# A change to a kernel

A Trainium2 kernel in raw Bass. Each change is traced through the code before it is run; then its result is given, and at the end why.

## The inputs

From the reference program:

~~~python
D_MODEL = 1024
BATCH = 1
SEQ = 1024
DEPTH = 2
DEC_BATCH = 8
DEC_SEQ = 1
PAST_LEN = 2048
PAGE_SIZE = 128
N_A = DEPTH // 2
N_B = DEPTH - N_A
GLA_HEADS = 4
GLA_DK = D_MODEL // 2 // GLA_HEADS
GLA_DV = (3 * D_MODEL // 4) // GLA_HEADS
GLA_QK = GLA_HEADS * GLA_DK
GLA_V = GLA_HEADS * GLA_DV
GLA_RANK = 16
GLA_TAU = 16.0
GLA_CHUNK = 64
HEAD_DIM = 64
DIL_KV_HEADS = 4
DIL_PAIRS = ((128, 1), (512, 4), (2048, 16))
N_GROUPS = len(DIL_PAIRS)
WIN_MAX = max(w for w, _ in DIL_PAIRS)
B_Q = N_GROUPS * DIL_KV_HEADS * HEAD_DIM
B_KV = DIL_KV_HEADS * HEAD_DIM
MEM_TOKENS = 256
MEM_HEADS = 4
MEM_Q = MEM_HEADS * HEAD_DIM
A_SPLITS = [GLA_QK, 2 * GLA_QK, 2 * GLA_QK + GLA_V, 2 * GLA_QK + 2 * GLA_V,
            2 * GLA_QK + 2 * GLA_V + GLA_RANK]
A_IN = 2 * GLA_QK + 2 * GLA_V + GLA_RANK + MEM_Q
A_OUT = GLA_V + MEM_Q
B_IN = B_Q + MEM_Q
B_OUT = B_KV + MEM_Q
D_FF = -(-8 * D_MODEL // (3 * 256)) * 256
ROPE_THETA = 10000.0
EPS = 1e-6
def setup_inputs(seed: int = 0) -> dict:
    key = jax.random.key(seed)
    ks = iter(jax.random.split(key, 32))
    def nrm(shape, scale):
        return jax.random.normal(next(ks), shape, jnp.float32) * scale
    def gain(shape):
        return 1.0 + nrm(shape, 0.05)
    win_rows = min(WIN_MAX, PAST_LEN)
    return {
        "x_prompt": nrm((BATCH, SEQ, D_MODEL), 1.0),
        "x_sample": nrm((DEC_BATCH, DEC_SEQ, D_MODEL), 1.0),
        "state_gla": nrm((N_A, DEC_BATCH, GLA_HEADS, GLA_DK, GLA_DV), 0.5),
        "cache_win_k": nrm((DEC_BATCH, win_rows, DIL_KV_HEADS, HEAD_DIM), 1.0),
        "cache_win_v": nrm((DEC_BATCH, win_rows, DIL_KV_HEADS, HEAD_DIM), 1.0),
        "cache_mem_k": nrm((DEPTH, DEC_BATCH, MEM_TOKENS, MEM_HEADS, HEAD_DIM), 1.0),
        "cache_mem_v": nrm((DEPTH, DEC_BATCH, MEM_TOKENS, MEM_HEADS, HEAD_DIM), 1.0),
        "mem_prompt": nrm((BATCH, MEM_TOKENS, D_MODEL), 1.0),
        "norm1": gain((DEPTH, D_MODEL)),
        "norm2": gain((DEPTH, D_MODEL)),
        "a_w_in": nrm((N_A, D_MODEL, A_IN), D_MODEL ** -0.5),
        "a_w_gate2": nrm((N_A, GLA_RANK, GLA_QK), GLA_RANK ** -0.5),
        "a_b_gate": nrm((N_A, GLA_QK), 0.1),
        "a_g_onorm": gain((N_A, GLA_DV)),
        "a_w_out": nrm((N_A, A_OUT, D_MODEL), A_OUT ** -0.5),
        "kv_norm": gain((D_MODEL,)),
        "w_kv": nrm((D_MODEL, 2 * B_KV), D_MODEL ** -0.5),
        "g_k": gain((HEAD_DIM,)),
        "b_w_in": nrm((N_B, D_MODEL, B_IN), D_MODEL ** -0.5),
        "b_g_q": gain((N_B, HEAD_DIM)),
        "b_w_out": nrm((N_B, B_OUT, D_MODEL), B_OUT ** -0.5),
        "mem_norm": gain((DEPTH, D_MODEL)),
        "w_mem_kv": nrm((DEPTH, D_MODEL, 2 * MEM_Q), D_MODEL ** -0.5),
        "g_mem_q": gain((DEPTH, HEAD_DIM)),
        "g_mem_k": gain((DEPTH, HEAD_DIM)),
        "w_ffn_gu": nrm((DEPTH, D_MODEL, 2 * D_FF), D_MODEL ** -0.5),
        "w_ffn_down": nrm((DEPTH, D_FF, D_MODEL), D_FF ** -0.5),
    }
def setup_inputs(seed=0):
    import zlib
    import numpy as np
    out = dict(_drawn_inputs(seed))
    spreads = {}
    factors = {'b_g_q': 8.0, 'g_mem_q': 8.0}
    for name, (base, spread) in spreads.items():
        noise = np.random.default_rng([zlib.crc32(name.encode()), seed]).standard_normal(out[name].shape)
        drawn = base * np.exp(spread * noise) if base else spread * noise
        out[name] = __import__('jax').numpy.asarray(drawn.astype(out[name].dtype))
    for name, factor in factors.items():
        out[name] = (out[name] * factor).astype(out[name].dtype)
    return out
~~~

## The kernel

This version passes the check below. Parts that the changes do not touch are left out, as marked.

~~~python
from contextlib import ExitStack
import numpy as np
import concourse.bass as bass
from concourse import mybir
F32 = mybir.dt.float32
F32R = mybir.dt.float32r
BF16 = mybir.dt.bfloat16
U8 = mybir.dt.uint8
ACT = mybir.ActivationFunctionType
ALU = mybir.AluOpType
AX = mybir.AxisListType
P = 128
D = 1024
KT = D // P
SEQ, NB = 1024, 8
T = SEQ + NB
CH = T // 3
NCH = 3
MEM = 256
HD = 64
# ... lines 21 to 26 left out
WSLOT = 3
NSTAGE = 5
NWIN = 129
GROUPS = ((P, 1), (512, 4), (2048, 16))
A_M, A_R, A_Q, A_K, A_V, A_G = range(0, 2), (2,), range(3, 7), range(7, 11), range(11, 17), range(17, 23)
NA_IN = 23
B_M, B_K, B_Q, B_V = range(0, 2), range(2, 4), range(4, 10), range(10, 12)
NB_IN = 12
NB_NORM = 30
# ... lines 36 to 45 left out
NG = 68
def chunk(c):
    return slice(c * CH, (c + 1) * CH)
# ... lines 49 to 53 left out
def last_added(order, c):
    return order.index((KT - 1 if c < NCH - 1 else KT - 2, c))
# ... lines 56 to 70 left out
def turned_pieces(rows, g, c):
    lo, n = c * CH, min(CH, SEQ - c * CH)
    out = []
    if g == 1:
        for nb in range(2):
            a, b = max(lo, 512 * nb), min(lo + n, 512 * nb + 512)
            if a < b:
                into = rows[:, 512 * nb:512 * nb + 512].rearrange("p (r m) -> p r m", r=4)[:, :, (a - 512 * nb) // 4:(b - 512 * nb) // 4]
                out.append((into, lambda v, a=a, b=b: v[:, a - lo:b - lo].rearrange("p (m r) -> p r m", r=4)))
    else:
        into = rows[:, 0:SEQ].rearrange("p (c m) -> p c m", c=8)[:, :, lo // 8:(lo + n) // 8]
        out.append((into, lambda v: v[:, 0:n].rearrange("p (m c) -> p c m", c=8)))
    if n < CH:
        out.append((rows[:, SEQ:T], lambda v: v[:, n:CH]))
    return out
def key_blocks(g, blk):
    before = {0: blk - 1 if blk >= 1 else None, 1: blk - 4 if blk >= 4 else None, 2: None}[g]
# ... lines 88 to 94 left out
def trunk_program(nc, x_d, mem_d, w_d, cst_d, lvl_d, tri_d, gain_d, gate2_d, rope_d, state_d,
# ... lines 96 to 98 left out
    with ctx:
# ... lines 100 to 105 left out
        ROW = T * 4
# ... lines 107 to 115 left out
        O_C = O_H + KT * ROW
        cst = at("cst", [P, NCST], O_C)
        ident, ones, head_ones = cst[:, 0:128], cst[:, 128:256], cst[:, 256:384]
        swap = cst[:, 384:512]
        smp_col = cst[:, 512:520]
        smp_head = cst[:, 520:776].rearrange("p (t m) -> p t m", t=2)
        gain = at("gain", [P, NG], O_C + 4128)
# ... lines 123 to 125 left out
        turn_in = at("turn_in", [P, 2, CH], O_C + 15360)
        zero = at("zero", [P, 1], O_C + 18112)
        O_L = O_C + 18144
# ... lines 129 to 166 left out
        rope = at("rope", [P, 2, T], O_L + 8 * ROW)
# ... lines 168 to 217 left out
        banks = [bank(i) for i in range(8)]
# ... lines 219 to 229 left out
        s_xt, s_hi, s_lo = sem("normed"), sem("hi_made"), sem("split")
        s_mm = sem("products")
        s_ev = sem("evacuated")
# ... lines 233 to 252 left out
        s_rope, s_rsw, s_rc, s_rs_ = (sem("rope_" + n) for n in ("landed", "swapped", "cos", "sin_and_sum"))
# ... lines 254 to 268 left out
        NORM_A1, NORM_A2, NORM_KV, NORM_B2 = (1 + 3 * i for i in range(4))
# ... lines 270 to 283 left out
        STEPS_A, STEPS_B, STEPS_AO = steps_of(NA_IN), steps_of(NB_IN), tiles_by_chunk(5)
# ... lines 285 to 296 left out
        def place_b(t, c):
            if (t, c) in STAGED:
                return stage[:, STAGED.index((t, c)) % NSTAGE]
            return dest_b(t)[0][:, chunk(c)]
        HEAD_B = [(place_b(t, c), dest_b(t)[1], c) for t, c in STEPS_B[:NB_NORM]]
        ROPE_B = [i for i, (t, c) in enumerate(STEPS_B[:NB_NORM]) if t not in B_M]
        ROPE_STAGED = [ROPE_B.index(STEPS_B.index(tc)) for tc in STAGED]
        HN_B = 10
        def rope_done(i):
            return HN_B + ROPE_B[i] + 1
        def ropes_before(n):
            return sum(1 for i in ROPE_B if i < n)
# ... lines 309 to 317 left out
        EV_KV = 8 + 3 * NA_IN
        EV_END = EV_KV + 3 * NB_IN
# ... lines 320 to 323 left out
        def own_columns(turned):
            return bass.AP(turned.tensor, turned.offset, [[512, P], [40, 4], [4, 2], [1, 4]])
# ... lines 326 to 340 left out
        def norm_half(n, half):
            return 2 * n + half
# ... lines 343 to 349 left out
        def _(sp):
# ... lines 351 to 372 left out
            def gates_in(hh):
                half = slice(HD * (hh % 2), HD * (hh % 2) + HD)
                rows = g_rows[hh // 3]
                sp.dma_start(rows[:, 0], g_spill[:, hh]).then_inc(s_gland, 16)
                sp.dma_start(rows[half, 1], g_spill[half, 4 + hh // 2]).then_inc(s_gland, 16)
# ... lines 378 to 417 left out
        def _(pool):
# ... lines 419 to 452 left out
            def widened(wide, rows):
                for m in range(2):
                    v = wide[:]
                    nc.gpsimd.tensor_copy(bass.AP(v.tensor, v.offset + P * m + m, [[2 * P * H, P], [2 * P, H], [32, 4]]),
                                          rows[:, :, SEQ + 4 * m:SEQ + 4 * m + 4]).then_inc(s_prep, 1)
# ... lines 458 to 486 left out
            def scaled(t):
# ... lines 488 to 490 left out
                rows = w_raw[:, u % WSLOT].rearrange("p (k m) -> p k m", k=KT)
                nc.gpsimd.tensor_tensor(rows, rows, gain[:, g0:g0 + KT].unsqueeze(2).broadcast_to([P, KT, P]), ALU.mult).then_inc(s_wg, 1)
# ... lines 493 to 517 left out
        def _(pe):
# ... lines 519 to 533 left out
            def norm_sum(n, nk, width):
                pe.wait_ge(s_fold, n)
                if norm_before(n) is not None:
                    pe.wait_ge(s_xt, norm_half(norm_before(n), 1))
                if n in (NORM_A2 + 2, NORM_B2 + 2):
                    pe.wait_ge(s_tsq, 24 if n < NORM_B2 else 48)
                for k in range(nk):
                    src = sq[:, k, 0:width] if n < NORM_A2 or NORM_KV <= n < NORM_B2 else sq[:, ((n - 1) % NCH, SQ_LAST)[k], 0:width]
# ... lines 542 to 548 left out
            def mem_tile(t):
# ... lines 550 to 556 left out
                if t >= 6:
                    pe.wait_ge(s_ev, t - 5)
# ... lines 559 to 571 left out
            def mem_attention(L, mq, n):
                if n in MEM_AT[L]:
                    i = MEM_AT[L].index(n)
# ... lines 575 to 585 left out
                if n - 2 in MEM_AT[L]:
                    a = NBLK * L + MEM_AT[L].index(n - 2)
# ... lines 588 to 592 left out
                if n - 4 in MEM_AT[L]:
                    i = MEM_AT[L].index(n - 4)
# ... lines 595 to 605 left out
            def step_product(u0, ev0, norm, n, t, c, between=None):
# ... lines 607 to 609 left out
                if n < 9:
                    pe.wait_ge(s_lo, norm_half(norm + c, 0))
                    middle = s_lo, norm_half(norm + c, 1)
                pe.wait_ge(s_ev, ev0 + max(n - 2, 0))
# ... lines 614 to 627 left out
            for n, (t, c) in enumerate(STEPS_A):
# ... lines 629 to 632 left out
                if n in MEM_TURN:
                    i = MEM_TURN.index(n)
# ... lines 635 to 640 left out
                if 0 <= i < 6:
                    pe.wait_ge(s_ev, 8 + 3 * (A_V[i] + 1))
# ... lines 643 to 686 left out
            def level_scores(hh, l):
# ... lines 688 to 692 left out
                if n == 1:
                    pe.wait_ge(s_ev, 8 + 3 * NA_IN)
# ... lines 695 to 730 left out
            def outs_turned(hh, half):
                rows = slice(HD * (hh % 2), HD * (hh % 2) + HD)
# ... lines 733 to 736 left out
                for b in range(4):
                    mm = pe.matmul(banks[5 + 2 * half][rows, b * P:(b + 1) * P], o_tok[:, 4 * half + b, P:DV], ident, start=True, stop=True)
# ... lines 739 to 752 left out
            def sample_updates(r):
# ... lines 754 to 758 left out
                for m in range(2):
                    for j in range(4):
                        rows = slice(32 * j, 32 * j + 32)
                        bk = banks[j if r == H - 1 else 4 + j]
                        mm = pe.matmul(bk[:, m * DV:(m + 1) * DV], k_one[rows, r, m], v_one[rows, r * DV:(r + 1) * DV], start=True, stop=True)
# ... lines 764 to 773 left out
            pe.wait_ge(s_ev, 8 + 3 * NA_IN - 1)
# ... lines 775 to 840 left out
            def swiglu(L, norm, u0, next_norm):
                def step(j, first=False, last=False):
                    def at_(base, k):
                        return base if first else k * j + base
                    def gate_up(q, c):
# ... lines 846 to 849 left out
                        if first and q < 2:
                            if 3 * q + c < 5:
                                pe.wait_ge(s_res, 24 * L + (21, 22, 23, 20, 24)[3 * q + c])
                            pe.wait_ge(s_lo, norm_half(norm + c, 0))
                            middle = s_lo, norm_half(norm + c, 1)
# ... lines 855 to 877 left out
                                mm.then_inc(s_mm, 1)
                            else:
                                mm.then_inc(s_wused, 2)
                            if late and n == KT + 4:
                                norm_sum(next_norm, 2, CH)
                    if first:
                        for c in range(NCH):
                            gate_up(0, c)
                            gate_up(1, c)
                            if c == 0:
                                norm_sum(norm + 2, 2, CH)
                        steps = [(q, c) for q in range(2, 4) for c in range(NCH)]
                    else:
                        steps = [(q, c) for q in range(4) for c in range(NCH)]
                    late = last and next_norm is not None
                    for q, c in steps[:-1] if late else steps:
                        gate_up(q, c)
                    pe.wait_ge(s_wlo, at_(u0 + 6, 6))
                    down(0, late)
                    if late:
                        pe.wait_ge(s_down, at_(24 * JFF * L + 6, 24))
                        gate_up(3, NCH - 1)
                    down(1, late)
                    down(2, late)
                step(0, first=True)
                with pe.Fori(1, JFF - 1) as j:
                    step(j)
                step(JFF - 1, last=True)
            swiglu(0, NORM_A2, U_FFA, NORM_KV)
            for n, (t, c) in enumerate(STEPS_B):
                if n < 3:
                    pe.wait_ge(s_down, 24 * JFF - 5 + n)
                if n - 3 in ROPE_B:
                    pe.wait_ge(s_rc, ropes_before(n - 2))
                step_product(U_KV, EV_KV, NORM_KV, n, t, c)
                if n == 0:
                    pe.wait_ge(s_down, 24 * JFF - 2)
                    norm_sum(NORM_KV + 1, HK, CH)
                if n == 2:
# ... lines 917 to 928 stand in the diff
                    mem_samples(1, SMP_PE.index(n))
            pe.wait_ge(s_ev, EV_END)
            pe.wait_ge(s_tri, 1)
            pe.wait_ge(s_hn, rope_done(-1))
            pe.wait_ge(s_ptk, 4 * NBLK)
            def keys_of(g, par, pair, blk):
                return tokens_of(k_b[par, pair], 0, blk) if g == 0 else kp[par, g - 1, pair, blk * P:(blk + 1) * P]
            def maxima_scores(i, pair, g):
                if g > 0:
                    pe.wait_ge(s_kp, 2 * g)
                per = 4 if g == 2 else 2
                for b in range(NBLK // per):
                    if g == 2:
                        masks = [(0, tri[:, 4:5].broadcast_to([P, 4, P]))]
                        pairs = [(4 * b + m, 4 * b + m) for m in range(4)]
                    else:
                        pairs, masks = [], []
                        for m, blk in enumerate(range(2 * b, 2 * b + 2)):
                            kbs = [kb for kb, _ in key_blocks(g, blk)]
                            pairs += [(blk, kb) for kb in (kbs if len(kbs) == 2 else kbs * 2)]
                            masks.append((2 * m, tri[:, 1:3] if len(kbs) == 2 else tri[:, 2:3].broadcast_to([P, 2, P])))
                    for x in range(2):
                        if i + x >= 4:
                            pe.wait_ge(s_m1, i + x - 3)
                        for m, mask in masks:
                            pe.matmul(banks[(i + x) % 4][:, m * P:m * P + mask.shape[1] * P], tri[:, 0], mask, start=(m == 0), stop=False,
                                      skip_group_check=True)
                    for m, (blk, kb) in enumerate(pairs):
                        for x in range(2):
                            mm = pe.matmul(banks[(i + x) % 4][:, m * P:(m + 1) * P], q_b[halves_of[x], 2 * g + pair, blk * P:(blk + 1) * P],
                                           keys_of(g, halves_of[x], pair, kb), start=False, stop=(m == 3), skip_group_check=True)
                            if m == 3:
                                mm.then_inc(s_w1, 1)
                    i += 2
                return i
            def window_samples(part):
                if part == 0:
                    pe.wait_ge(s_wqb, 13)
                    pe.wait_ge(s_wkn, 3)
# ... lines 968 to 1105 left out
        def _(act):
            act.dma_start(mt[:, HK:KT], mem_d[:, HK:KT]).then_inc(s_mem[1], 16)
            act.dma_start(cst[:], cst_d).then_inc(s_cst, 16)
            act.dma_start(gain[:], gain_d).then_inc(s_gain, 16)
            nc.scalar.preload_act_table_set("natural_log_exp_and_others")
            def rstd_of(bank_, out, scale, log_sem, exp_sem, n):
                nc.scalar.activation(out, bank_, ACT.Ln, scale=scale, bias=EPS).then_inc(log_sem, 1)
                act.wait_ge(log_sem, n + 1)
                nc.scalar.activation(out, out, ACT.Exp, scale=-0.5).then_inc(exp_sem, 1)
# ... lines 1115 to 1122 left out
            def unit_hi(u):
# ... lines 1124 to 1126 left out
                nc.scalar.activation(w_hi[:, u % WSLOT], w_raw[:, u % WSLOT], ACT.Copy).then_inc(s_whi, 1)
# ... lines 1128 to 1130 left out
            def norm_hi_half(n, dst, half):
                act.wait_ge(s_xt, norm_half(n, half))
                k = slice(HK * half, HK * (half + 1))
                nc.scalar.activation(dst[:, k], xt[:, k], ACT.Copy).then_inc(s_hi, 1)
# ... lines 1135 to 1150 left out
            for half in range(2):
                act.wait_ge(s_mx0, half + 1)
                k = slice(HK * half, HK * (half + 1))
                nc.scalar.activation(x_hi[:, k, T - 2 * MEM:T - MEM], mem_xt[:, 0, k], ACT.Copy).then_inc(s_mh0, 1)
            unit_hi(2)
            chunk_square(0, 0)
            for t in range(8):
# ... lines 1158 to 1160 left out
                nc.scalar.activation(dst, banks[t % 6][:, 0:MEM], ACT.Copy).then_inc(s_ev, 1)
                unit_hi(t + WSLOT)
                if t == 0:
                    chunk_square(0, 1)
                    act.wait_ge(s_xt, 1)
                    nc.scalar.activation(x_hi[:, :, T - MEM:T], mem_xt[:, 1], ACT.Copy).then_inc(s_hi, 1)
# ... lines 1167 to 1174 left out
            act.wait_ge(s_ev, 8)
            act.dma_start(mv_d, mv_raw[:]).then_inc(s_out, 16)
            def mem_attention(L, n):
                if n in MEM_AT[L]:
                    a = NBLK * L + MEM_AT[L].index(n)
                    act.wait_ge(s_nb, a + 1)
                    for par in range(2):
                        for r in range(2):
                            j = 2 * par + r
                            head = banks[3 + par][:, r * MEM:(r + 1) * MEM]
                            op = nc.scalar.activation(head, head, ACT.Exp,
                                                      scale=HD ** -0.5, bias=nbias[:, j:j + 1], accum_out=psums[:, j:j + 1])
                    op.then_inc(s_pe, 1)
                if n - 2 in MEM_AT[L]:
                    a = NBLK * L + MEM_AT[L].index(n - 2)
# ... lines 1190 to 1192 left out
                    for b in range(2):
                        op = nc.scalar.activation(mem_pt[L][:, 4 * b:4 * b + 4], banks[3 + b][:].rearrange("p (j m) -> p j m", j=4), ACT.Copy)
                        op.then_inc(s_ptk, 1)
            def mem_samples(L, part):
                bk, dp, dst4, p_blk = mem_bk, dps[L], dst4s[L], p_blks[L]
                if part == 0:
                    act.wait_ge(s_dnb, 2 * L + 2)
                    nc.scalar.activation(dp[:], bk, ACT.Exp, scale=HD ** -0.5, bias=dst4[:, 1:2], accum_out=dst4[:, 2:3]).then_inc(s_dpe, 1)
                if part == 1:
                    act.wait_ge(s_dpt, L + 1)
                    for kt in range(2):
                        nc.scalar.activation(own_blocks(p_blk[:, kt], 2 * NB * 32), own_columns(bk[:, kt * P:(kt + 1) * P]), ACT.Copy).then_inc(s_dptk, 1)
            def gates(hh, part):
                z, temp = gate_bufs[hh]
                for c in range(NCH if part == 0 else 0):
# ... lines 1208 to 1215 left out
                    nc.scalar.activation(z[:, chunk(c)], banks[(3 if hh == 0 else 4) + c][:, 0:CH], ACT.Identity,
                                         bias=gain[:, G_BIAS + hh:G_BIAS + hh + 1]).then_inc(s_zb, 1)
                if part == 1 and hh >= 2:
                    act.wait_ge(s_la, hh)
                if part == 1:
# ... lines 1221 to 1223 left out
                    nc.scalar.activation(temp, temp, ACT.Exp, scale=-1.0).then_inc(s_zt, 1)
# ... lines 1225 to 1227 left out
            def sample_decay(hh):
                act.wait_ge(s_la, hh + 1)
                nc.scalar.activation(a_smp[:, hh], gate_bufs[hh][0][:, SEQ:T], ACT.Exp, scale=1.0 / TAU).then_inc(s_as, 1)
            for n, (t, c) in enumerate(STEPS_A):
                rows, scale = P, 1.0
                if t in A_Q:
                    dst, scale = q_a[:, t - A_Q[0], chunk(c)], float(P) ** -0.5
# ... lines 1235 to 1243 left out
                elif t in A_R:
                    dst, rows = glr[:, chunk(c)], 16
# ... lines 1246 to 1252 left out
                nc.scalar.activation(dst, banks[n % 3][0:rows, 0:CH], ACT.Silu if t in A_G else ACT.Copy, scale=scale).then_inc(s_ev, 1)
                if n < len(HEAD_A):
                    if HN_MK + n >= 4:
                        act.wait_ge(s_ev, 8 + n + 1)
# ... lines 1257 to 1277 left out
                if n == 3 * NA_IN - 3:
                    act.wait_ge(s_df, 1)
                    nc.scalar.activation(dec0[:], dec0[:], ACT.Exp, scale=1.0 / TAU).then_inc(s_ex, 1)
                if t in A_G and c == NCH - 1:
                    act.wait_ge(s_ev, 8 + 3 * (t + 1))
# ... lines 1283 to 1285 left out
            act.wait_ge(s_ev, 8 + 3 * NA_IN)
            nc.scalar.preload_act_table_set("natural_log_exp_and_others")
            def keys_kept(hh):
# ... lines 1289 to 1292 left out
                for b in range(2):
                    nc.scalar.activation(k_tok[:, 4 * b:4 * b + 4], banks[2 * (n % 2) + b][:].rearrange("p (j m) -> p j m", j=4), ACT.Copy).then_inc(s_kt, 1)
            def outs_normed(hh, half):
# ... lines 1296 to 1306 left out
                nc.scalar.activation(rs, ss, ACT.Ln, scale=1.0 / DV, bias=EPS).then_inc(s_orm, 1)
                act.wait_ge(s_orm, k + 2)
                nc.scalar.activation(rs, rs, ACT.Exp, scale=-0.5).then_inc(s_orm, 1)
                act.wait_ge(s_orm, k + 3)
                for b in range(4):
                    op = nc.scalar.activation(o_toks[hh // 3][:, 4 * half + b], out(b), ACT.Copy, scale=rs[:, b:b + 1])
                op.then_inc(s_osc, 1)
            def sample_kept(r):
# ... lines 1315 to 1318 left out
                nc.scalar.activation(o_st[:, 1, r:r + 1], o_st[:, 0, r:r + 1], ACT.Ln, scale=1.0 / DV, bias=EPS).then_inc(s_sst, 1)
                act.wait_ge(s_sst, 4 * r + 2)
                nc.scalar.activation(o_st[:, 1, r:r + 1], o_st[:, 1, r:r + 1], ACT.Exp, scale=-0.5).then_inc(s_sst, 1)
                act.wait_ge(s_sst, 4 * r + 3)
                nc.scalar.activation(v_one[:, r * DV:(r + 1) * DV], out, ACT.Copy, scale=o_st[:, 1, r:r + 1]).then_inc(s_sst, 1)
            def decays(hh, l):
                n = NSTEP * hh + l
                if l < NLEV:
                    act.wait_ge(s_df, NLEV * hh + l + 1)
                    nc.scalar.activation(dec[:, n % 3], dec[:, n % 3], ACT.Exp, scale=1.0 / TAU).then_inc(s_ex, 1)
# ... lines 1329 to 1332 left out
                if l == NLEV:
                    nc.scalar.activation(dec[:, n % 3], b_cum[:], ACT.Exp, scale=1.0 / TAU).then_inc(s_ex, 1)
                    if hh >= 1:
                        act.wait_ge(s_ex, NSTEP * hh)
                    nc.scalar.activation(b_sum[:], b_cum[:, P - 1::P], ACT.Copy, scale=1.0 / TAU).then_inc(s_bs, 1)
                    return
                act.wait_ge(s_bs, hh + 1)
                for b in range(NBLK):
                    cols = slice(b * P, (b + 1) * P)
                    op = nc.scalar.activation(dec[:, n % 3, cols], b_cum[:, cols], ACT.Exp, scale=-1.0 / TAU, bias=b_sum[:, b:b + 1])
                op.then_inc(s_ex, 1)
            def between_decays(hh, l):
                if hh == 0:
# ... lines 1346 to 1351 left out
                    if l == 1:
                        act.wait_ge(s_sx, SX_VALUES)
                        nc.scalar.activation(v_one[:, 0:512], banks[4][:], ACT.Copy).then_inc(s_sxk, 1)
                        nc.scalar.activation(v_one[:, 512:768], banks[5][:, 0:256], ACT.Copy).then_inc(s_sxk, 1)
                    if l in (3, 4):
                        mem_samples(0, l - 3)
                    if l == 5:
                        act.wait_ge(s_sx, SX_KEYS)
                        for i in range(2):
                            nc.scalar.activation(k_one[:, 2 * i:2 * i + 2].rearrange("p h m d -> p (h m d)"), banks[4 + i][:], ACT.Copy).then_inc(s_sxk, 1)
# ... lines 1362 to 1366 left out
                if l == 4:
                    if hh >= 1:
                        act.wait_ge(s_st, NBLK * hh)
                    nc.scalar.activation(b_end[:], b_cums[hh % 2][:, P - 1::P], ACT.Exp, scale=1.0 / TAU).then_inc(s_be, 1)
# ... lines 1371 to 1384 left out
            def mix_hi(rows, cols, src):
                return nc.scalar.activation(x_hi[:, rows, cols], src, ACT.Copy)
# ... lines 1387 to 1431 left out
            def swiglu(L, u0, mm0, late):
                def step(j, first=False, last=False):
                    def at_(base, k):
                        return base if first else k * j + base
                    for f in range(2):
                        for c in range(NCH):
                            if c < NCH - 1:
                                act.wait_ge(s_mm, at_(mm0 + (2 * c + 1 if first and f == 0 else 4 * f + c + 1), MM_FF))
                            else:
                                act.wait_ge(s_wused, at_(u0 + 2 * f + 1, 6))
                            done = 6 * JFF * L + 3 * f + c - 2
                            if done > 0 or not first:
                                act.wait_ge(s_hid, at_(done, 6))
                            nc.scalar.activation(sil[:, c], banks[c][:, 0:CH], ACT.Silu).then_inc(s_sil, 1)
                        if last and f == 1:
                            nc.scalar.preload_act_table_set("natural_log_exp_and_others")
                        for c in range(NCH):
                            if last and f == 1 and c == NCH - 1:
                                norm_square(0)
                            act.wait_ge(s_hid, at_(6 * JFF * L + 3 * f + c + 1, 6))
                            nc.scalar.activation(hid_hi[:, f, chunk(c)], hid[:, c], ACT.Copy).then_inc(s_hhi, 1)
                step(0, first=True)
                with act.Fori(1, JFF - 1 if late else JFF) as j:
                    step(j)
                if late:
                    step(JFF - 1, last=True)
            def norm_square(c, halves_=range(2)):
                for half in halves_:
                    act.wait_ge(s_down, 24 * (JFF - 1) + KT * c + HK * (half + 1))
                    act.wait_ge(s_sum, NORM_KV + c)
                    k = slice(HK * half, HK * (half + 1))
                    nc.scalar.activation(sq[:, k], h[:, k, chunk(c)], ACT.Square).then_inc(s_sq, 1)
            swiglu(0, U_FFA, MM_FFA, True)
            norm_rstd(NORM_KV, CH)
            norm_square(1, [0])
            norm_hi_half(NORM_KV, x_hi[:, :, chunk(0)], 0)
            norm_hi_half(NORM_KV, x_hi[:, :, chunk(0)], 1)
            norm_square(1, [1])
            def kept(n):
                t, c = STEPS_B[n]
# ... lines 1472 to 1480 stand in the diff
                    if n < NB_NORM:
                        act.wait_ge(s_ev, EV_KV + n + 1)
                        head_square(HN_B + n, HEAD_B[n][0])
            kept(0)
            norm_rstd(NORM_KV + 1, CH)
            norm_square(2)
            norm_hi(NORM_KV + 1, x_hi[:, :, chunk(1)])
            act.dma_start(rope[:], rope_d).then_inc(s_rope, 16)
            for n in range(3 * NB_IN):
                if n >= 1:
                    kept(n)
                if n == 2:
                    norm_rstd(NORM_KV + 2, CH)
                if 1 <= n <= NB_NORM:
                    head_rstd(HN_B + n - 1, CH)
                if n == 2:
                    norm_hi(NORM_KV + 2, x_hi[:, :, chunk(2)])
                if n == 2:
                    act.dma_start(h_spill, h[:]).then_inc(s_hsp, 16)
                if n == 6:
                    act.wait_ge(s_hsp, 16)
                    act.dma_start(cks[1][:], cmk_d[1]).then_inc(s_cache, 16)
                    act.dma_start(cvs[1][0][:], cmv_d[1, :, 0]).then_inc(s_cache, 16)
                mem_attention(1, n)
                if n == CV_AT:
                    act.wait_ge(s_dsc, 2)
                    act.dma_start(cvs[1][1][:], cmv_d[1, :, 1]).then_inc(s_cache, 16)
                if n in SMP_ACT:
                    mem_samples(1, SMP_ACT.index(n))
                if n == NB_NORM + 2:
                    act.wait_ge(s_hn, HN_B + NB_NORM)
                    act.dma_start(tri_raw[:], tri_d).then_inc(s_tri_in, 16)
                    act.wait_ge(s_hn, rope_done(-1))
                    act.dma_start(kwin_d, k_b[:]).then_inc(s_out, 16)
            act.wait_ge(s_wused, U_KV + NB_IN)
            act.wait_ge(s_ev, EV_END)
            act.dma_start(vwin_d, v_b[:]).then_inc(s_out, 16)
            act.wait_ge(s_dpo, 3)
# ... lines 1519 to 1522 left out
            nc.scalar.activation(pd[:], banks[6][:, 0:3 * NWIN].rearrange("p (g m) -> p g m", g=3), ACT.Exp, scale=HD ** -0.5,
# ... lines 1524 to 1526 left out
            for g in range(3):
                nc.scalar.activation(own_blocks(pw_blk[:, g], 3 * NB * 32), own_columns(banks[7][:, g * P:(g + 1) * P]), ACT.Copy).then_inc(s_dptk_, 1)
            for i in range(12):
                g, b = i // 4, i % 4
                act.wait_ge(s_v3t, i + 1)
                nc.scalar.activation(v3[:, g, 2 * b:2 * b + 2].rearrange("p n (t x e) -> p (n t) x e", t=2, e=HD)[:, :, 0::2],
                                     banks[4 + i % 2][:].rearrange("p (n x e) -> p n x e", n=4, e=HD), ACT.Copy).then_inc(s_v3, 1)
            def sums_copied(pair, b):
# ... lines 1535 to 1539 left out
                for x in range(2):
                    nc.scalar.activation(o_rl[halves_of[x], 512 * b:512 * b + 512], banks[4 + 2 * x + b][halves_of[1 - x]], ACT.Copy).then_inc(s_wl, 1)
            for i in range(2 * NW):
# ... lines 1543 to 1547 left out
                for x in range(2):
                    nc.scalar.activation(pw[:, i % 2, x, 0:n], banks[2 * (i % 2) + x][:, 0:n * P].rearrange("p (n m) -> p n m", n=n), ACT.Exp,
                                         scale=HD ** -0.5).then_inc(s_we, 1)
# ... lines 1551 to 1558 left out
            nc.scalar.activation(mix_hi0[:, 0:2], tok_b[:, :, chunk(0)], ACT.Copy).then_inc(s_chi, 1)
            nc.scalar.activation(mix_hi0[:, 2:3], mq_b[:, 0:1, chunk(0)], ACT.Copy)
            nc.scalar.activation(mix_hi3[:], mq_b[:, 1:2, chunk(0)], ACT.Copy).then_inc(s_chi, 1)
            for c in (1, 2):
                nc.scalar.activation(x_hi[:, 2:4, chunk(c)], mq_b[:, :, chunk(c)], ACT.Copy).then_inc(s_chi, 1)
            sums_copied(1, 1)
            for c in (1, 2):
                act.wait_ge(s_wod, 3 + c)
                nc.scalar.activation(x_hi[:, 0:2, chunk(c)], tok_b[:, :, chunk(c)], ACT.Copy).then_inc(s_chi, 1)
            residual_squares(1, STEPS_BO, NORM_B2, {14: [("rstd", 0)], 17: [("hi", 0)], 22: [("rstd", 1), ("hi", 1)], 23: [("rstd", 2), ("hi", 2)]})
            swiglu(1, U_FFB, MM_FFB, False)
            for c in range(NCH):
                for rows in ((slice(0, KT),) if c < NCH - 1 else (slice(0, 5), slice(5, 7), slice(7, KT))):
                    act.wait_ge(s_down, 48 * JFF - KT * (NCH - 1 - c) - (KT - rows.stop))
                    act.dma_start(y_d[:, rows, chunk(c)], h[:, rows, chunk(c)]).then_inc(s_out, 16)
            act.wait_ge(s_out, 16 * 9)
        @block.vector
        def _(dve):
# ... lines 1577 to 1585 left out
            def norm_apply(n, src, g0, dst, done=s_xt):
                w = src.shape[2]
                dve.wait_ge(s_rs, n + 1)
                for k in range(KT):
                    op = nc.vector.scalar_tensor_tensor(out=dst[:, k], in0=src[:, k], scalar=gain[:, g0 + k:g0 + k + 1],
                                                        in1=norm_bank(n, w), op0=ALU.mult, op1=ALU.mult)
# ... lines 1592 to 1594 left out
            def norm_lo(n, dst, hi, src):
                for half in range(2 if n else 1):
                    k = slice(HK * half, HK * (half + 1)) if n else slice(0, KT)
                    dve.wait_ge(s_hi, norm_half(n, half) if n else 1)
                    nc.vector.tensor_tensor(dst[:, k], src[:, k], hi[:, k].bitcast(F32), ALU.subtract).then_inc(s_lo, 1)
            def apply_chunk(n, c, g0):
                if n >= 1:
                    dve.wait_ge(s_lo, norm_half(n - 1, 1))
# ... lines 1603 to 1605 left out
            def head_apply(i, src, g, dst):
                dve.wait_ge(s_hrs, i + 1)
                nc.vector.scalar_tensor_tensor(out=dst, in0=src, scalar=gain[:, g:g + 1], in1=banks[6][:, 0:src.shape[1]],
                                               op0=ALU.mult, op1=ALU.mult).then_inc(s_hn, 1)
# ... lines 1610 to 1625 left out
            def mem_attention(L, mq, n):
                if n in MEM_AT[L]:
                    a = NBLK * L + MEM_AT[L].index(n)
# ... lines 1629 to 1636 left out
                    nc.vector.tensor_scalar(nbias, nmax, HD ** -0.5, None, ALU.mult).then_inc(s_nb, 1)
                if n - 1 in MEM_AT[L]:
                    a = NBLK * L + MEM_AT[L].index(n - 1)
# ... lines 1640 to 1646 left out
                    for par in range(2):
                        pair = slice(2 * par, 2 * par + 2)
                        op = nc.vector.tensor_tensor(mem_pr[L][:, pair], banks[3 + par][:].rearrange("p (r m) -> p r m", r=2),
                                                     rsums[:, pair].unsqueeze(2).broadcast_to([P, 2, MEM]), ALU.mult)
                    op.then_inc(s_pn, 1)
                if n - 4 in MEM_AT[L]:
                    i = MEM_AT[L].index(n - 4)
# ... lines 1654 to 1659 left out
            def cumulate(hh, blocks=range(NBLK)):
                z = gate_bufs[hh][0]
                dve.wait_ge(s_la, hh + 1)
                for b in blocks:
                    cols = slice(b * P, (b + 1) * P)
                    nc.vector.tensor_tensor_scan(b_cums[hh % 2][:, cols], ones, z[:, cols], 0.0, ALU.mult, ALU.add).then_inc(s_bc, 1)
            for n in range(3 * NA_IN):
# ... lines 1667 to 1679 left out
                if n in MEM_TURN:
                    i = MEM_TURN.index(n)
# ... lines 1682 to 1694 left out
            def mem_samples(L, mq, part):
# ... lines 1696 to 1705 left out
                if part == 1:
# ... lines 1707 to 1709 left out
                    nc.vector.tensor_scalar(dst4[:, 1:2], dst4[:, 0:1], HD ** -0.5, None, ALU.mult).then_inc(s_dnb, 1)
                if part == 2:
# ... lines 1712 to 1714 left out
                    nc.vector.tensor_scalar(dp[:], dp[:], dst4[:, 3:4], None, ALU.mult).then_inc(s_dpn, 1)
                if part == 3:
                    dve.wait_ge(s_dpo, 2 * L + 1)
                    nc.vector.tensor_tensor(dp[:], bk, smp_head.rearrange("p t m -> p (t m)"), ALU.mult).then_inc(s_dpn, 1)
# ... lines 1719 to 1721 left out
            def decayed(hh, l):
                n = NSTEP * hh + l
                dve.wait_ge(s_ex, n + 1)
                if l == NLEV:
                    dve.wait_ge(*((s_go, 2 * hh) if hh >= 1 else (s_dpo, 1)))
                    nc.vector.tensor_tensor(q_dec[:], q_a[:, hh, 0:SEQ], dec[:, n % 3], ALU.mult).then_inc(s_mu, 1)
# ... lines 1728 to 1730 left out
                if l == NLEV + 1:
                    nc.vector.tensor_tensor(dqk[:, n % 2], k_a[:, hh, 0:SEQ], dec[:, n % 3], ALU.mult).then_inc(s_mu, 1)
# ... lines 1733 to 1736 left out
                nc.vector.tensor_tensor(xlo, halves(k_a[:, hh, 0:SEQ], s)[0], elo, ALU.mult)
                nc.vector.tensor_tensor(xhi, halves(q_a[:, hh, 0:SEQ], s)[1], ehi, ALU.mult).then_inc(s_mu, 1)
            def keep(hh, l):
# ... lines 1740 to 1748 left out
                if l < NLEV:
                    s = 2 ** l
                    for b in range(2):
                        into = s_accs[hh % 2][:, 4 * b:4 * b + 4].rearrange("p b (n h s) -> p b n h s", h=2, s=s)[:, :, :, 1]
                        mask = halves(lvl[:, l], s)[1].unsqueeze(1).broadcast_to(list(into.shape))
                        scores = banks[2 * (n % 2) + b][:].rearrange("p (b n h s) -> p b n h s", b=4, h=2, s=s)[:, :, :, 1]
                        op = nc.vector.copy_predicated(into, mask, scores)
# ... lines 1756 to 1761 left out
            def states(hh, half):
                for b in range(4 * half, 4 * half + 4):
# ... lines 1764 to 1773 left out
                    else:
                        dve.wait_ge(s_st, NBLK * hh + b)
                        nc.vector.scalar_tensor_tensor(out=st[:, b], in0=st[:, b - 1], scalar=b_end[:, b:b + 1], in1=up,
                                                       op0=ALU.mult, op1=ALU.add).then_inc(s_st, 1)
            def sample_states(r):
# ... lines 1779 to 1781 left out
                for b in range(NB):
                    bk = banks[b % 4 if r == H - 1 else 4 + b % 4]
                    nc.vector.scalar_tensor_tensor(out=st_ring[r % 2][:, b], in0=st_ring[r % 2][:, b], scalar=a_smp[:, r, b:b + 1],
                                                   in1=bk[:, (b // 4) * DV:(b // 4 + 1) * DV], op0=ALU.mult, op1=ALU.add).then_inc(s_sn, 1)
            def outs_gated(hh, half):
                rows = slice(HD * (hh % 2), HD * (hh % 2) + HD)
# ... lines 1788 to 1791 left out
                nc.vector.scalar_tensor_tensor(out=o_a[:, hh, cols], in0=banks[4 + 2 * half][:], scalar=gain[:, G_ON:G_ON + 1],
                                               in1=g[:, 0, cols], op0=ALU.mult, op1=ALU.mult)
                nc.vector.scalar_tensor_tensor(out=o_a[rows, 4 + hh // 2, cols], in0=banks[5 + 2 * half][rows], scalar=gain[rows, G_ON + 1:G_ON + 2],
                                               in1=g[rows, 1, cols], op0=ALU.mult, op1=ALU.mult).then_inc(s_y, 1)
            dve.wait_ge(s_ev, 8 + 3 * (A_K[-1] + 1))
# ... lines 1797 to 1831 left out
            def mix_lo(rows, cols, src):
                return nc.vector.tensor_tensor(x_lo[:, rows, cols], src, x_hi[:, rows, cols].bitcast(F32), ALU.subtract)
# ... lines 1834 to 1837 left out
            for c in range(NCH):
# ... lines 1839 to 1843 left out
                if c == 1:
                    dve.wait_ge(s_sx, SX_OUTS)
                    dve.wait_ge(s_gsmp, 16)
                    for rows, bk, g0 in ((slice(0, 4), banks[1], G_ON), (slice(4, 6), banks[2], G_ON + 1)):
                        n = rows.stop - rows.start
                        for j in range(4):
                            op = nc.vector.scalar_tensor_tensor(out=o_a[:, rows, SEQ + j:T:4],
                                                                in0=bk[:, 0:n * P].rearrange("p (n m) -> p n m", n=n)[:, :, 32 * j:32 * j + 2],
                                                                scalar=gain[:, g0:g0 + 1], in1=g_smp[:, rows, j::4], op0=ALU.mult, op1=ALU.mult)
# ... lines 1853 to 1858 left out
            def add_residual(L, order, mm0, u0, per_unit, norm, g0, between):
                n_added = added_before(order, 3 * KT)
                mm = 0
                def square_added(m):
# ... lines 1863 to 1867 left out
                    if t > 1:
                        dve.wait_ge(s_tacc, n_added * L + added_before(order, order.index((t - 1, c)) + 1))
# ... lines 1870 to 1890 left out
            def swiglu(L, u0, mm0, last_norm):
                def step(j, first=False, last=False):
                    def at_(base, k):
                        return base if first else k * j + base
                    def hidden(f, c):
# ... lines 1896 to 1903 left out
                        nc.vector.tensor_tensor(hid[:, c], sil[:, c], banks[3 + c][:, 0:CH], ALU.mult).then_inc(s_hid, 1)
# ... lines 1905 to 1940 left out
            def wide_apply(n, c):
                dve.wait_ge(s_lo, norm_half(n - 1, 1))
                dve.wait_ge(s_rs, n + 1)
                for half in range(2):
                    k = slice(HK * half, HK * (half + 1))
                    nc.vector.tensor_tensor(xt[:, k], h[:, k, chunk(c)], norm_bank(n, CH).unsqueeze(1).broadcast_to([P, HK, CH]), ALU.mult).then_inc(s_xt, 1)
            def lo_half(n, c, half):
                k = slice(HK * half, HK * (half + 1))
                dve.wait_ge(s_hi, norm_half(n, half))
                nc.vector.tensor_tensor(x_lo[:, k, chunk(c)], xt[:, k], x_hi[:, k, chunk(c)].bitcast(F32), ALU.subtract).then_inc(s_lo, 1)
            def norm_in_last_step(n):
                if n == KT - 1:
                    fold(SQ_KV, NORM_KV, CH)
                if n == KT + 6:
                    wide_apply(NORM_KV, 0)
                if n == 2 * KT + 3:
                    lo_half(NORM_KV, 0, 0)
                if n == 2 * KT + 5:
                    lo_half(NORM_KV, 0, 1)
            swiglu(0, U_FFA, MM_FFA, norm_in_last_step)
            half_fold(SQ_KV + 1)
            wide_apply(NORM_KV + 1, 1)
            lo_chunk(NORM_KV + 1, 1)
            half_fold(SQ_KV + 2)
            dve.wait_ge(s_rope, 16)
            for n in range(3 * NB_IN):
                if n == 3:
                    wide_apply(NORM_KV + 2, 2)
                    lo_chunk(NORM_KV + 2, 2)
                if n in ROPE_B:
                    x, g, c = HEAD_B[n]
                    i = ROPE_B.index(n)
                    dve.wait_ge(s_hsq, HN_B + n + 1)
                    if i in ROPE_STAGED:
                        j = ROPE_STAGED.index(i)
                        if j == 0:
                            dve.wait_ge(s_hsp, 16)
                        if j >= NSTAGE:
                            dve.wait_ge(s_hn, rope_done(ROPE_STAGED[j - NSTAGE]))
                    nc.vector.scalar_tensor_tensor(out=x, in0=banks[n % 3][:, 0:CH], scalar=gain[:, g:g + 1], in1=rope[:, 0, chunk(c)],
                                                   op0=ALU.mult, op1=ALU.mult).then_inc(s_rc, 1)
                if n - 1 in ROPE_B:
# ... lines 1983 to 1989 stand in the diff
                    nc.vector.tensor_tensor(x, x, turned, ALU.add).then_inc(s_rs_, 1)
                    dve.wait_ge(s_hrs, HN_B + n)
                    dve.wait_ge(s_rs_, 2 * i + 2)
                    if i in ROPE_STAGED:
                        t = STAGED[ROPE_STAGED.index(i)][0]
                        for into, of in turned_pieces(q_b[:, t - B_Q[0]], (t - B_Q[0]) // 2, c):
                            op = nc.vector.tensor_tensor(into, of(x), of(root), ALU.mult)
                        op.then_inc(s_hn, 1)
                    else:
                        nc.vector.tensor_tensor(x, x, root, ALU.mult).then_inc(s_hn, 1)
                elif 1 <= n <= NB_NORM:
                    x, g, c = HEAD_B[n - 1]
                    head_apply(HN_B + n - 1, x, g, x)
                mem_attention(1, mq_b, n)
                if n in SMP_DVE:
                    if n == SMP_DVE[0]:
                        dve.wait_ge(s_hn, HN_B + 8)
                    mem_samples(1, mq_b, SMP_DVE.index(n))
                if n == NB_NORM + 3:
                    dve.wait_ge(s_hn, rope_done(-1))
                    nc.vector.memset(qw_blk[:], 0.0).then_inc(s_wqb, 1)
                    dve.wait_ge(s_wqb, 1)
                    for g in range(3):
                        for t2 in range(2):
                            for par in range(2):
                                v = qw_blk[halves_of[par], g, t2]
                                diag = bass.AP(v.tensor, v.offset + 2 * t2 + par, [[3 * 2 * NB * 32, HD], [36, NB]])
                                nc.vector.tensor_copy(diag, q_b[halves_of[par], 2 * g + t2, SEQ:T]).then_inc(s_wqb, 1)
            dve.wait_ge(s_tri_in, 16)
            nc.vector.tensor_copy(tri[:], tri_raw[:]).then_inc(s_tri, 1)
            dve.wait_ge(s_wused, U_KV + NB_IN)
            def head_row(hh):
                nc.vector.tensor_copy(sel[:, hh], ident[0:H, hh:hh + 1].broadcast_to([H, P])).then_inc(s_sel, 1)
            def maxima(i, pair, g):
                per = 4 if g == 2 else 2
                for b in range(NBLK // per):
                    for hh in (2 * pair, 2 * pair + 1):
                        dve.wait_ge(s_w1, i + 1)
                        nc.vector.tensor_reduce(m_col[:, g, hh, per * b:per * (b + 1)], banks[i % 4][:].rearrange("p (n m) -> p n m", n=per),
# ... lines 2029 to 2031 left out
            def window_samples(part):
                if part == 0:
# ... lines 2034 to 2036 left out
                    nc.vector.tensor_scalar(wst[:, 1:2], wst[:, 0:1], HD ** -0.5, None, ALU.mult).then_inc(s_db, 1)
                if part == 1:
# ... lines 2039 to 2041 left out
                    nc.vector.tensor_scalar(pd[:], pd[:], wst[:, 3:4], None, ALU.mult).then_inc(s_dp, 1)
# ... lines 2043 to 2045 left out
                    nc.vector.tensor_scalar(wst[:, 8:16], smp_col, wst[:, 4:5], None, ALU.mult).then_inc(s_dn, 1)
                if part == 2:
                    dve.wait_ge(s_dnb_, 1)
                    nc.vector.tensor_tensor(v_new[:], banks[6][:, 384:384 + 2 * NB].rearrange("p (t b) -> p t b", t=2), v_b[:, :, SEQ:T],
                                            ALU.mult).then_inc(s_dvn, 1)
                if part == 3:
                    dve.wait_ge(s_do, 1)
                    nc.vector.tensor_tensor(w_own[:], banks[6][:, 0:256], smp_head.rearrange("p t m -> p (t m)"), ALU.mult).then_inc(s_dp, 1)
# ... lines 2054 to 2085 left out
            nc.vector.tensor_scalar(nm_row[:], m_row[:], -1.0, None, ALU.mult).then_inc(s_nm, 1)
# ... lines 2087 to 2093 left out
            def scaled(pair, b):
# ... lines 2095 to 2105 left out
                nc.vector.tensor_tensor(tok_b[:, pair, cols], o_sb[:, cols], o_rl[:, cols], ALU.mult).then_inc(s_wod, 1)
            def last_scaled(part, cols):
                nc.vector.reciprocal(o_rl[:, cols], o_rl[:, cols]).then_inc(s_wor, 1)
                dve.wait_ge(s_wor, 4 + part)
                for x in range(2):
                    op = nc.vector.tensor_tensor(tok_b[halves_of[x], 1, cols], banks[5 + 2 * x][halves_of[x], cols.start - 512:cols.stop - 512],
                                                 o_rl[halves_of[x], cols], ALU.mult)
# ... lines 2113 to 2136 left out
def _constants():
# ... lines 2138 to 2141 left out
    swap = (i[:, None] == (i[None, :] ^ 32)) * 1.0
# ... lines 2143 to 2145 left out
    cst = np.concatenate([ident, np.ones((P, P)), head, swap, smp, smp_head], axis=1).astype(np.float32)
# ... lines 2147 to 2162 left out
    rope = np.stack([np.concatenate([cos] * 4), np.concatenate([-sin, sin] * 2)], 1).astype(np.float32)
    return cst, lvl, tri, rope
# ... lines 2165 to 2176 left out
def kernel(x_prompt, x_sample, state_gla, cache_win_k, cache_win_v, cache_mem_k, cache_mem_v, mem_prompt,
# ... lines 2178 to 2189 left out
    cst, lvl, tri, rope = _constants()
# ... lines 2191 to 2209 left out
    rows = [n_past - dil * np.arange(1, win // dil + 1) for win, dil in GROUPS]
    wk = np.stack([cache_win_k[:, ix] for ix in rows]).reshape(3, NB, P, 2, P).transpose(4, 3, 0, 1, 2)
    wv = np.stack([cache_win_v[:, ix] for ix in rows]).reshape(3, NB, P, 256).transpose(2, 0, 1, 3)
    arrays = dict(x=x, mem=_rows(mem_prompt[0]), w=weights, cst=cst, lvl=lvl, tri=tri, gain=gains, gate2=a_w_gate2[0],
                  rope=rope, state=state_gla[0].transpose(1, 2, 0, 3), cmk=ck, cmv=cv, wink=wk, winv=wv)
# ... lines 2215 to 2229 left out
~~~

## The check

Each version is built for the chip and then run in the instruction-level simulator with its race detector on. The run must end, and the outputs must be finite and agree with the reference within bounds. A version can fail by a data race, a semaphore race, a deadlock, NaN or inf, wrong values, a read of memory that it has not written, or a refusal by the build. The simulator fills memory that was never written with NaN and refuses most reads of bytes that still belong to an earlier tile.

## Change 1, to the kernel above

~~~diff
--- before.py
+++ after.py
@@ -917,12 +917,6 @@
                     norm_sum(NORM_KV + 2, HK, CH)
                 if 1 <= n <= NB_NORM:
                     head_sum(HN_B + n - 1, CH)
-                if n - 1 in ROPE_B:
-                    i = ROPE_B.index(n - 1)
-                    pe.wait_ge(s_ev, EV_KV + n)
-                    if i:
-                        pe.wait_ge(s_rs_, 2 * i)
-                    pe.matmul(banks[7][:, 0:CH], swap, turn_in[:, i % 2], start=True, stop=True).then_inc(s_rsw, 1)
                 mem_attention(1, mq_b, n)
                 if n in SMP_PE:
                     pe.wait_ge(s_hn, rope_done(-1))
@@ -1472,9 +1466,14 @@
                 tile_ready(act, MM_KV, U_KV, t, c)
                 if n in ROPE_B:
                     i, g = ROPE_B.index(n), HEAD_B[n][1]
-                    if i >= 2:
-                        act.wait_ge(s_rsw, i - 1)
-                    nc.scalar.activation(turn_in[:, i % 2], banks[n % 3][:, 0:CH], ACT.Copy, scale=gain[:, g:g + 1]).then_inc(s_ev, 1)
+                    if i == 0:
+                        act.wait_ge(s_xt, norm_half(NORM_KV, 1))
+                    if i:
+                        act.wait_ge(s_rs_, 2 * i)
+                    for q in range(4):
+                        rows, into = slice(32 * q, 32 * q + 32), slice(32 * (q ^ 1), 32 * (q ^ 1) + 32)
+                        op = nc.scalar.activation(banks[7][into, 0:CH], banks[n % 3][rows, 0:CH], ACT.Copy, scale=gain[rows, g:g + 1])
+                    op.then_inc(s_ev, 1)
                     head_square(HN_B + n, banks[n % 3][:, 0:CH])
                 else:
                     nc.scalar.activation(place_b(t, c), banks[n % 3][:, 0:CH], ACT.Copy).then_inc(s_ev, 1)
@@ -1983,7 +1982,7 @@
                     x, g, c = HEAD_B[n - 1]
                     i = ROPE_B.index(n - 1)
                     turned, root = banks[7][:, 0:CH], banks[6][:, 0:CH]
-                    dve.wait_ge(s_rsw, i + 1)
+                    dve.wait_ge(s_ev, EV_KV + n)
                     nc.vector.tensor_tensor(turned, turned, rope[:, 1, chunk(c)], ALU.mult).then_inc(s_rs_, 1)
                     dve.wait_ge(s_rc, i + 1)
                     dve.wait_ge(s_rs_, 2 * i + 1)
~~~

### Trace

1. Hunks in order.
 - PE, B loop: the `swap` matmul into `banks[7]` is removed, with its waits `s_ev >= EV_KV + n` and `s_rs_ >= 2 * i` and the increment of `s_rsw`.
 - ACT, `kept(n)`: the wait on `s_rsw` and the write of `turn_in` go. Four 32-partition activations now write `banks[7]` from `banks[n % 3]`, after `s_xt` (i == 0) or `s_rs_ >= 2 * i` (i > 0). The last of the four increments `s_ev`.
 - DVE: the wait for `turned` moves from `s_rsw >= i + 1` to `s_ev >= EV_KV + n`.

2. Does the quadrant move compute the same thing? The constant is `swap = (i[:, None] == (i[None, :] ^ 32))`, so output partition m takes input m ^ 32. The new loop sends 0-31 to 32-63, 32-63 to 0-31, 64-95 to 96-127, and 96-127 to 64-95. The gain is `gain[rows, g:g + 1]` with the source's rows, as it was when `turn_in` was scaled before the turn. The values agree.

3. Are the operands legal? ScalarE may read and write PSUM, and the write must have a 4-byte dtype. The banks are read as fp32 elsewhere (512 columns fill one). Starts at 0/32/64/96 with 32 partitions each stay within a quadrant. A partition shift on ACT already occurs in `o_rl[halves_of[x], ...]` read from `banks[...][halves_of[1 - x]]`. The width CH = 344 fits 512 columns. Source bank 0..2 and target bank 7 differ. No refusal is visible here.

4. Does one increment cover four writes? The Trainium skill's PSUM page says the ScalarE queue is strict FIFO, and the increment sits on the last activation itself. DVE then waits `s_ev >= EV_KV + n` in iteration n for rope step n-1. The count after `kept(n-1)` is EV_KV + n, so the number is right.

5. Who else uses bank 7 around the first rope? Before the loop ACT runs `norm_hi_half(NORM_KV, ..., 1)`, which waits `s_xt >= norm_half(NORM_KV, 1)`, so the new i == 0 wait is already met. `norm_bank` and the order in `steps_of` are left out, so the bank of norm NORM_KV + 2 cannot be settled from printed lines. At the far end, PE's `mem_samples(1, ...)` is behind `pe.wait_ge(s_hn, rope_done(-1))`, which follows every rope's use of bank 7.

6. Does PE lose an ordering it needed for banks 0..2? `step_product` keeps `s_ev >= ev0 + max(n - 2, 0)`, and for DVE's read of the same bank the loop keeps `pe.wait_ge(s_rc, ropes_before(n - 2))`. The bodies of `head_sum` and `head_square` are left out, but neither is altered. The removed PE waits guarded bank 7 and `turn_in`, which PE no longer touches for the rope.

7. Is reuse of bank 7 guarded? DVE gives two increments per rope: the in-place multiply makes `s_rs_` 2i + 1 and the add `tensor_tensor(x, x, turned, ALU.add)` makes it 2i + 2. ACT for rope i waits `s_rs_ >= 2 * i`, so both bank 7 accesses of rope i-1 are complete. The data hazard closes. The question left is whether that wait can always be met.

8. Place of the wait against DVE's order. Take consecutive rope steps n-1 (index i-1) and n (index i).
 - ACT, `kept(n)`: `act.wait_ge(s_rs_, 2 * i)`, four activations, `s_ev`, then `head_square(HN_B + n, ...)`.
 - DVE, iteration n: first `if n in ROPE_B:` with `dve.wait_ge(s_hsq, HN_B + n + 1)` and the cosine multiply. Only then `if n - 1 in ROPE_B:` with the sine multiply and the add of rope i-1, which bring `s_rs_` to 2i.
 ACT therefore needs DVE's second block of iteration n, and DVE's first block of iteration n needs ACT's `head_square(HN_B + n)`.

9. Could `s_hsq` reach HN_B + n + 1 some other way? The counted head norms are HN_B = 10 before this loop, and `kept` makes one square per n < 30, always on ACT. After `kept(n-1)` the matching count is 10 + n, and DVE asks for 11 + n. The one that supplies it is the square of step n, placed after ACT's new wait. The increment inside `head_square` is in a left-out line, but this numbering, and `head_sum(HN_B + n - 1)`, fit one per square.

10. Do consecutive rope steps exist? `ROPE_B` holds the steps of the first 30 whose tile is not in `B_M` = 0, 1. Two tiles by three chunks give at most 6 non-rope steps, so at least 24 of 30 are rope steps. Six separators cannot isolate 24 steps, so a consecutive pair is unavoidable whatever `steps_of` returns.

11. Trips by number. The first rope, i = 0, has no `s_rs_` wait. An isolated rope passes: if n-1 is not a rope, rope i-1 was finished by DVE in an iteration at or before n-1, whose waits need only ACT work through step n-1. At the first consecutive pair, for instance n-1 with i-1 = 3 and n with i = 4, `s_rs_` stands at 6 while ACT wants 8. DVE must run the rope 3 block to give 7 and 8, but it stands at `s_hsq >= 11 + n`, with `s_hsq` at 10 + n. Neither moves. Any middle or last pair would have the same form.

12. Why the earlier form ran: the `s_rs_ >= 2 * i` wait was on PE one step later, at iteration n + 1, and ACT waited only `s_rsw >= i - 1`, thanks to two `turn_in` slots. ACT's square of step n did not depend on rope i-1's add. With bank 7 as the only slot, that slack is gone. PE then stalls too.

13. Weighing. The swap arithmetic, operands and bank 7 reuse hold. The cycle between `act.wait_ge(s_rs_, 2 * i)` and `dve.wait_ge(s_hsq, HN_B + n + 1)` arises on every schedule at the first adjacent rope pair. A bank 7 overlap with the norm NORM_KV + 2 is only unseen, with no printed line for it. The forecast is a hang.

Verdict before the run: it deadlocks (chance of passing: 3 in 100).

### Result

The version deadlocked.

~~~text
DeadlockException: Deadlock detected!
simulate(): machine quiescent with 22 timeline(s) still parked — deadlock:
  core 0 I-11093: parked on SemWait { wait: SyncWait { sync_type: semaphore, id: 192, ant_name: Some("rope_sin_and_sum"), wait_mode: sem_ge_imm, wait_value: Some(6), wait_reg: None }, receive_overhead_ns: 8 }
  core 0 I-13254: parked on SemWait { wait: SyncWait { sync_type: semaphore, id: 127, ant_name: Some("head_squares"), wait_mode: sem_ge_imm, wait_value: Some(20), wait_reg: None }, receive_overhead_ns: 7 }
[cut]
~~~

## Trying a fix

Step 8 found it. The message's `rope_sin_and_sum` 6 is ACT's `2 * i` at i = 3; its `head_squares` 20 is DVE's `HN_B + n + 1` at n = 9. The square must precede ACT's wait, and `s_rc` must then keep the two engines' bank reads apart.

~~~diff
--- before.py
+++ after.py
@@ -1467,6 +1467,8 @@
                 if n in ROPE_B:
                     i, g = ROPE_B.index(n), HEAD_B[n][1]
+                    head_square(HN_B + n, banks[n % 3][:, 0:CH])
                     if i == 0:
                         act.wait_ge(s_xt, norm_half(NORM_KV, 1))
+                    act.wait_ge(s_rc, i + 1)
                     if i:
                         act.wait_ge(s_rs_, 2 * i)
@@ -1475,5 +1477,4 @@
                         op = nc.scalar.activation(banks[7][into, 0:CH], banks[n % 3][rows, 0:CH], ACT.Copy, scale=gain[rows, g:g + 1])
                     op.then_inc(s_ev, 1)
-                    head_square(HN_B + n, banks[n % 3][:, 0:CH])
                 else:
                     nc.scalar.activation(place_b(t, c), banks[n % 3][:, 0:CH], ACT.Copy).then_inc(s_ev, 1)
~~~

The square releases DVE's cosine multiply, and DVE then finishes rope i-1 using only the earlier `s_ev` count, so `s_rs_` reaches `2 * i`. The `s_rc` wait also keeps ACT's quadrant reads after DVE's read of the same bank when a rope is isolated. The counts stay equal. Remaining risks are a left-out wait in `head_square` and unseen users of `banks[7]`; a pass is likely. Chance of passing: 84 in 100.

The patched version passed the check.

The run confirms that moving the square cures the cycle; the patched version was not run on a chip. The added `s_rc` wait was not tested alone. It matters for isolated ropes, as `s_rs_` already orders adjacent ones. "DVE then finishes rope i-1" holds only for its sine multiply and its add; the multiply by `root` comes later and still waits for `s_hrs`, which the count `2 * i` does not need. "its `head_squares` 20 is DVE's" is likely, not certain: PE's `head_sum` at n = 10 would likely want that count too.

## Why change 1 failed

The rule comes from the code's order: an engine must not wait for work that sits behind a wait only its own later instruction can meet. Before the change, ACT's `s_rsw >= i - 1` asked for an older rope's turn, and the `s_rs_` wait stood on PE. By the Trainium skill's hang page on unsatisfiable semaphore waits, a chip would hang too (not run).

The trace in hindsight. The forecast was right. Step 8 decided it, and steps 9 and 10 support it. Step 11 gave ropes 3 and 4 with values 6 and 8 as an instance; the message shows 6 wanted, which gives ropes 2 and 3. The 4 reached is a count from the code, not a printed value.

Step 9 rested on the left-out increment in `head_square`; the pass with the square moved earlier bears out that dependence. Step 10 did not need the left-out `steps_of`. Step 12 put the lost slack down to the single slot; the patched version keeps bank 7 as the only slot and passes, so the square's place behind the wait was what closed the cycle.

Step 5's doubt about bank 7 against NORM_KV + 2 rested on left-out lines. The patched version still writes bank 7 from ACT, and its simulator run reported no race there.

To carry over. When a wait is added or moves to another engine, compare the wait's place, and what stands behind it, with the releasing engine's order; in a loop, take two adjacent steps by number.
